# Reordering of the main-bank slots in the SSD scan (score, gate and transpose order across PE, ACT and DVE)

A Trainium2 kernel in raw Bass, reviewed for correctness before it was run.

## The reference

~~~python
import math
import jax, jax.numpy as jnp
from jax import lax
import numpy as np
D_MODEL = 1024
BATCH = 1
SEQ = 1024
DEPTH = 1
POOL_WINDOWS = (2, 4, 8, 16)
POOL_GROUPS = len(POOL_WINDOWS)
POOL_WIDTH = D_MODEL
POOL_GROUP_DIM = POOL_WIDTH // POOL_GROUPS
SSM_EXPAND = 2
SSM_INNER = SSM_EXPAND * D_MODEL
SSM_HEAD_DIM = 64
SSM_HEADS = SSM_INNER // SSM_HEAD_DIM
SSM_GROUPS = 8
SSM_HEADS_PER_GROUP = SSM_HEADS // SSM_GROUPS
SSM_STATE = 128
SSM_CONV = 4
SSM_CHUNK = 128
SSM_CONV_DIM = SSM_INNER + 2 * SSM_GROUPS * SSM_STATE
SSM_NORM_GROUP = SSM_INNER // SSM_GROUPS
N_BRANCHES = 2
SPLITS = (
    POOL_WIDTH,
    POOL_WIDTH + SSM_INNER,
    POOL_WIDTH + SSM_INNER + SSM_CONV_DIM,
    POOL_WIDTH + SSM_INNER + SSM_CONV_DIM + SSM_HEADS,
    POOL_WIDTH + SSM_INNER + SSM_CONV_DIM + SSM_HEADS + D_MODEL,
)
IN_COLS = POOL_WIDTH + SSM_INNER + SSM_CONV_DIM + SSM_HEADS + N_BRANCHES * D_MODEL
PEER_HEADS = 8
PEER_KEYS = 128
PEER_EXPERTS = PEER_KEYS * PEER_KEYS
PEER_QUERY = 256
PEER_HALF = PEER_QUERY // 2
PEER_TOPK = 16
PEER_BLOCK = 128
DN_ALPHA = (2.0 * DEPTH) ** 0.25
DN_BETA = (8.0 * DEPTH) ** -0.25
LN_EPS = 1e-5
RMS_EPS = 1e-5
kernel_name = "hybrid_pool_ssd_peer_deepnorm"
def layer_norm(x, g, b):
    xf = x.astype(jnp.float32)
    mu = jnp.mean(xf, axis=-1, keepdims=True)
    xc = xf - mu
    var = jnp.mean(xc * xc, axis=-1, keepdims=True)
    return (xc * lax.rsqrt(var + LN_EPS) * g.astype(jnp.float32) + b.astype(jnp.float32)).astype(x.dtype)
def pool_mixer(u, pool_w, pool_scale):
    b, l, _ = u.shape
    uf = u.astype(jnp.float32).reshape(b, l, POOL_GROUPS, POOL_GROUP_DIM)
    cs = jnp.cumsum(uf, axis=1)
    pos = jnp.arange(1, l + 1, dtype=jnp.float32)
    means = []
    for gi, w in enumerate(POOL_WINDOWS):
        c = cs[:, :, gi]
        lagged = jnp.pad(c, ((0, 0), (w, 0), (0, 0)))[:, :l]
        count = jnp.minimum(pos, float(w))[None, :, None]
        means.append((c - lagged) / count)
    pooled = jnp.stack(means, axis=2) - uf
    mixed = jnp.einsum('blgc,gcd->blgd', pooled, pool_w.astype(jnp.float32))
    return (mixed.reshape(b, l, POOL_WIDTH) * pool_scale.astype(jnp.float32)).astype(u.dtype)
def causal_depthwise_conv(v, w, bias):
    out = lax.conv_general_dilated(
        v, w[:, None, :], window_strides=(1,), padding=[(SSM_CONV - 1, 0)],
        dimension_numbers=('NWC', 'WIO', 'NWC'), feature_group_count=v.shape[-1])
    return out + bias
def seg_decay(acum):
    q = acum.shape[-1]
    mask = jnp.tril(jnp.ones((q, q), dtype=bool))
    diff = acum[..., :, None] - acum[..., None, :]
    return jnp.exp(jnp.where(mask, diff, -jnp.inf))
def ssd_scan(x, dt, a, bmat, cmat):
    b, l = x.shape[0], x.shape[1]
    nc = l // SSM_CHUNK
    G, R, P, N, Q = SSM_GROUPS, SSM_HEADS_PER_GROUP, SSM_HEAD_DIM, SSM_STATE, SSM_CHUNK
    xd = (x.astype(jnp.float32) * dt[..., None]).reshape(b, nc, Q, G, R, P)
    adt = (dt * a).reshape(b, nc, Q, G, R)
    acum = jnp.cumsum(adt, axis=2).transpose(0, 1, 3, 4, 2)
    bc = bmat.astype(jnp.float32).reshape(b, nc, Q, G, N)
    cc = cmat.astype(jnp.float32).reshape(b, nc, Q, G, N)
    lmat = seg_decay(acum)
    cb = jnp.einsum('bclgn,bcsgn->bcgls', cc, bc)
    y_diag = jnp.einsum('bcgls,bcgrls,bcsgrp->bclgrp', cb, lmat, xd)
    decay_states = jnp.exp(acum[..., -1:] - acum)
    states = jnp.einsum('bclgn,bcgrl,bclgrp->bcgrpn', bc, decay_states, xd)
    chunk_decay = jnp.exp(acum[..., -1])
    def step(h, inp):
        st, dc = inp
        return h * dc[..., None, None] + st, h
    h0 = jnp.zeros((b, G, R, P, N), jnp.float32)
    _, prev = lax.scan(step, h0, (jnp.moveaxis(states, 1, 0), jnp.moveaxis(chunk_decay, 1, 0)))
    prev = jnp.moveaxis(prev, 0, 1)
    y_off = jnp.einsum('bclgn,bcgrpn,bcgrl->bclgrp', cc, prev, jnp.exp(acum))
    return (y_diag + y_off).reshape(b, l, SSM_HEADS, P)
def ssm_mixer(z, xbc, dt_raw, conv_w, conv_b, dt_bias, a_log, d_skip, norm_w, out_w):
    b, l, _ = z.shape
    xbc = jax.nn.silu(causal_depthwise_conv(xbc, conv_w, conv_b))
    xs = xbc[..., :SSM_INNER].reshape(b, l, SSM_HEADS, SSM_HEAD_DIM)
    bm = xbc[..., SSM_INNER:SSM_INNER + SSM_GROUPS * SSM_STATE].reshape(b, l, SSM_GROUPS, SSM_STATE)
    cm = xbc[..., SSM_INNER + SSM_GROUPS * SSM_STATE:].reshape(b, l, SSM_GROUPS, SSM_STATE)
    dt = jax.nn.softplus(dt_raw.astype(jnp.float32) + dt_bias.astype(jnp.float32))
    a = -jnp.exp(a_log.astype(jnp.float32))
    y = ssd_scan(xs, dt, a, bm, cm)
    y = y + d_skip.astype(jnp.float32)[:, None] * xs.astype(jnp.float32)
    y = y.reshape(b, l, SSM_INNER) * jax.nn.silu(z.astype(jnp.float32))
    yg = y.reshape(b, l, SSM_GROUPS, SSM_NORM_GROUP)
    yg = yg * lax.rsqrt(jnp.mean(yg * yg, axis=-1, keepdims=True) + RMS_EPS)
    y = (yg.reshape(b, l, SSM_INNER) * norm_w.astype(jnp.float32)).astype(z.dtype)
    return y @ out_w
def peer(x, w_q, sub_keys, expert_u, expert_v):
    b, l, d = x.shape
    t = b * l
    xt = x.reshape(t, d)
    q = (xt @ w_q).reshape(t, PEER_HEADS, 2, PEER_HALF).astype(jnp.float32)
    s = jnp.einsum('thkc,knc->thkn', q, sub_keys.astype(jnp.float32))
    top_s, top_i = lax.top_k(s, PEER_TOPK)
    cand_s = top_s[:, :, 0, :, None] + top_s[:, :, 1, None, :]
    cand_i = top_i[:, :, 0, :, None] * PEER_KEYS + top_i[:, :, 1, None, :]
    best_s, best_pos = lax.top_k(cand_s.reshape(t, PEER_HEADS, PEER_TOPK * PEER_TOPK), PEER_TOPK)
    expert_idx = jnp.take_along_axis(cand_i.reshape(t, PEER_HEADS, PEER_TOPK * PEER_TOPK), best_pos, axis=-1)
    gate = jax.nn.softmax(best_s, axis=-1)
    nb = t // PEER_BLOCK
    def block(args):
        xb, ib, gb = args
        h = jnp.einsum('td,thkd->thk', xb, expert_u[ib])
        act = (jax.nn.gelu(h.astype(jnp.float32), approximate=False) * gb).astype(xb.dtype)
        return jnp.einsum('thk,thkd->td', act, expert_v[ib])
    out = lax.map(block, (xt.reshape(nb, PEER_BLOCK, d),
                          expert_idx.reshape(nb, PEER_BLOCK, PEER_HEADS, PEER_TOPK),
                          gate.reshape(nb, PEER_BLOCK, PEER_HEADS, PEER_TOPK)))
    return out.reshape(b, l, d)
def setup_inputs(seed: int = 0) -> dict:
    key = jax.random.key(seed)
    ks = jax.random.split(key, 20)
    f32 = jnp.float32
    nrm = lambda k, shape, scale: jax.random.normal(k, shape, f32) * scale
    dt0 = jnp.exp(jax.random.uniform(ks[6], (DEPTH, SSM_HEADS), f32)
                  * (math.log(0.1) - math.log(0.001)) + math.log(0.001))
    return {
        "x": nrm(ks[0], (BATCH, SEQ, D_MODEL), 1.0),
        "w_in": nrm(ks[1], (DEPTH, D_MODEL, IN_COLS), D_MODEL ** -0.5),
        "pool_w": nrm(ks[2], (DEPTH, POOL_GROUPS, POOL_GROUP_DIM, POOL_GROUP_DIM), POOL_GROUP_DIM ** -0.5),
        "pool_scale": 1.0 + nrm(ks[3], (DEPTH, POOL_WIDTH), 0.02),
        "conv_w": nrm(ks[4], (DEPTH, SSM_CONV, SSM_CONV_DIM), SSM_CONV ** -0.5),
        "conv_b": nrm(ks[5], (DEPTH, SSM_CONV_DIM), 0.02),
        "dt_bias": dt0 + jnp.log(-jnp.expm1(-dt0)),
        "a_log": jnp.log(jax.random.uniform(ks[7], (DEPTH, SSM_HEADS), f32, 1.0, 16.0)),
        "d_skip": 1.0 + nrm(ks[8], (DEPTH, SSM_HEADS), 0.02),
        "ssm_norm_w": 1.0 + nrm(ks[9], (DEPTH, SSM_INNER), 0.02),
        "ssm_out": nrm(ks[10], (DEPTH, SSM_INNER, D_MODEL), SSM_INNER ** -0.5),
        "w_out": nrm(ks[11], (DEPTH, D_MODEL, D_MODEL), D_MODEL ** -0.5 * DN_BETA),
        "ln1_g": 1.0 + nrm(ks[12], (DEPTH, D_MODEL), 0.02),
        "ln1_b": nrm(ks[13], (DEPTH, D_MODEL), 0.02),
        "w_q": nrm(ks[14], (DEPTH, D_MODEL, PEER_HEADS * PEER_QUERY), D_MODEL ** -0.5),
        "sub_keys": nrm(ks[15], (DEPTH, 2, PEER_KEYS, PEER_HALF), PEER_HALF ** -0.5),
        "expert_u": nrm(ks[16], (DEPTH, PEER_EXPERTS, D_MODEL), D_MODEL ** -0.5),
        "expert_v": nrm(ks[17], (DEPTH, PEER_EXPERTS, D_MODEL), DN_BETA),
        "ln2_g": 1.0 + nrm(ks[18], (DEPTH, D_MODEL), 0.02),
        "ln2_b": nrm(ks[19], (DEPTH, D_MODEL), 0.02),
    }
def reference(x, w_in, pool_w, pool_scale, conv_w, conv_b, dt_bias, a_log, d_skip, ssm_norm_w,
              ssm_out, w_out, ln1_g, ln1_b, w_q, sub_keys, expert_u, expert_v, ln2_g, ln2_b):
    h = x
    for i in range(DEPTH):
        proj = h @ w_in[i]
        pool_in, z, xbc, dt_raw, g_pool, g_ssm = jnp.split(proj, SPLITS, axis=-1)
        a_out = pool_mixer(pool_in, pool_w[i], pool_scale[i])
        m_out = ssm_mixer(z, xbc, dt_raw, conv_w[i], conv_b[i], dt_bias[i], a_log[i],
                          d_skip[i], ssm_norm_w[i], ssm_out[i])
        merged = jax.nn.sigmoid(g_pool) * a_out + jax.nn.sigmoid(g_ssm) * m_out
        h = layer_norm(DN_ALPHA * h + merged @ w_out[i], ln1_g[i], ln1_b[i])
        h = layer_norm(DN_ALPHA * h + peer(h, w_q[i], sub_keys[i], expert_u[i], expert_v[i]),
                       ln2_g[i], ln2_b[i])
    return h
_drawn_inputs = setup_inputs
def setup_inputs(seed=0):
    import zlib
    import numpy as np
    out = dict(_drawn_inputs(seed))
    spreads = {}
    factors = {'pool_scale': 3.237, 'd_skip': 3.517, 'ssm_norm_w': 2.791, 'ln2_g': 2.907, 'ln2_b': 2.842}
    for name, (base, spread) in spreads.items():
        noise = np.random.default_rng([zlib.crc32(name.encode()), seed]).standard_normal(out[name].shape)
        drawn = base * np.exp(spread * noise) if base else spread * noise
        out[name] = __import__('jax').numpy.asarray(drawn.astype(out[name].dtype))
    for name, factor in factors.items():
        out[name] = (out[name] * factor).astype(out[name].dtype)
    return out
~~~

## The kernel before

This version passed the check below.

Parts that the change does not touch are left out, as marked.

~~~python
from contextlib import ExitStack
import concourse.bass as bass
from concourse import mybir
ALU = mybir.AluOpType
ACT = mybir.ActivationFunctionType
AX = mybir.AxisListType
F32 = mybir.dt.float32
I32 = mybir.dt.int32
U32 = mybir.dt.uint32
BF16 = mybir.dt.bfloat16
ds = bass.ds
P = 128
SEQ = 1024
D = 1024
KD = D // P
T = 256
NT = T // P
CHUNK = (1, 1, 2, 2, 2)
NC = len(CHUNK)
TILES = SEQ // P
FIRST = [sum(CHUNK[:c]) for c in range(NC + 1)]
WINDOWS = (2, 4, 8, 16)
HALO = 16
INNER = 2 * D
HEADS = 32
HD = 64
GROUPS = 8
HG = HEADS // GROUPS
GW = HG * HD
TAPS = 4
PH = 8
KEYS = 128
TOPK = 16
UNITS = NT * PH
CANDIDATES = ((1, 0, 0, 8), (1, 1, 0, 4), (0, 0, 2, 6), (0, 1, 2, 2),
              (1, 0, 8, 8), (1, 1, 4, 4), (0, 0, 8, 8), (0, 1, 4, 4), (1, 2, 2, 3), (0, 2, 3, 2), (1, 3, 3, 1))
FIRST_CAND = sum(n for _, _, _, n in CANDIDATES[:4])
NCAND = sum(n for _, _, _, n in CANDIDATES)
EXPERTS = KEYS * KEYS
ALPHA = 2.0 ** 0.25
EPS = 1e-5
NEG = -1e30
LOWEST = -3.4028234663852886e38
RING = 4
AJ = 4
BA, BC, BW, BD = 8 * AJ, 12, 4, 8
BLOCKS = BA + BC + BW + BD
MA, MC, MW, MD = 12, 8, 4, 8
TA, TW, TD = 12, 4, 8
ROWS = 12
DIAGS = 8
HALF = P // 2
LEAD = 28
PAIRED = 800
GROUP = 4
LEAD2 = 7
WIDE = 10
AHEAD = 5
TILE = PH * TOPK
PAIRS = TILES * TILE
WIDTHS = ((128, 28, 16, 42, 24), (40, 6, 6, 12, 12), (88, 16, 10, 34, 32), (124, 26, 16, 40, 38), (128, 28, 16, 42, 42))
EARLY = 24
BEGIN = [EARLY + sum(map(sum, WIDTHS[1:c])) - (0 if c else sum(WIDTHS[0])) for c in range(NC)]
END = EARLY + sum(map(sum, WIDTHS[1:]))
PA, PC, PW, PD = 32, 7, 16, 42
ATC = AJ * PA
ATW = ATC + 4 * PC
ATD = ATW + PW
EDGES = (0, ATC, ATW, ATD, ATD + PD, ATD + 2 * PD)
def step(c, off):
    stage = max(n for n in range(5) if EDGES[n] <= max(off, 0))
    length = EDGES[stage + 1] - EDGES[stage]
    return BEGIN[c] + sum(WIDTHS[c][:stage]) + (off - EDGES[stage]) * WIDTHS[c][stage] // length
def position(p):
    c = max(c for c in range(NC) if BEGIN[c] <= p)
    at = p - BEGIN[c]
    for stage, width in enumerate(WIDTHS[c]):
        if at < width:
            return c, EDGES[stage] + at * (EDGES[stage + 1] - EDGES[stage]) // width
        at -= width
def step_of_v(q):
    if q >= PAIRED:
        return q + LEAD2
    return min(q + LEAD, PAIRED)
DECAYS = (7, 8, 10, 11)
CONV = (0, 1, 3, 4)
FILL = 3
def made_main(c, m):
    if CHUNK[c] == NT:
        return True
    if m < AJ * MA:
        return m % MA not in DECAYS[2:]
    return not AJ * MA + MC + 2 <= m < AJ * MA + MC + 4
def made_turn(c, m):
    if m < AJ * TA:
        return not (c < FILL and m % TA in CONV or CHUNK[c] < NT and m % TA in (6, 9))
    return CHUNK[c] == NT or not AJ * TA + 2 <= m < AJ * TA + 4
def ordinals(made, n):
    table, total = [], 0
    for c in range(NC):
        table.append([])
        for m in range(n):
            table[c].append(total)
            total += made(c, m)
    return table + [[total]]
MAIN_AT = ordinals(made_main, AJ * MA + MC + MW + MD)
TURN_AT = ordinals(made_turn, AJ * TA + TW + TD)
# ... lines 108 to 122 left out
SHARES = ((0.0, 0.0, 0.0, 0.0), (0.3, 0.7, 1.0, 1.0), (0.3, 0.7, 1.0, 1.0), (0.8, 0.8, 1.0, 1.0), (0.8, 0.8, 1.0, 1.0))
def assign_rows():
    on_pe, due = [], 0.0
    for q in range(PAIRS):
        due += share_of_pe(step_of_v(q))
        edge = not 4 <= q % TILE < TILE - 3
        on_pe.append(due >= 1 and not edge)
        if on_pe[-1]:
            due -= 1
        elif edge:
            due = min(due, 1.0)
    order, count = [], {True: 0, False: 0}
    at = 0
    for p in range(PAIRED + 1):
        steps = [(0, p)] if p < PAIRED else []
        while at < PAIRED and step_of_v(at) == p:
            steps.append((1, at))
            at += 1
        for table, q in steps:
            by_pe = table == 1 and on_pe[q]
            count[by_pe] += 1
            order.append((table, q, by_pe, count[by_pe]))
# ... lines 145 to 149 left out
SETTLE = 6
def spans_of_bank():
    found = []
    for c in range(NC):
# ... lines 154 to 156 left out
        while p < end:
            stop = min(end, (p // TILE + 1) * TILE)
            if stop - p > SETTLE:
                found.append((c, first, p, stop))
# ... lines 161 to 163 left out
BANKED = spans_of_bank()
ON_PE, ORDER, BOTH = assign_rows()
PLACE = {(table, q): n for n, (table, q, _, _) in enumerate(ORDER)}
SCAN_ROWS, ZY_ROWS = 3, 2
GUESTS = SCAN_ROWS + ZY_ROWS
ENTER, LEAVE = 8, 4
# ... lines 170 to 175 left out
def assign_buffers():
    used, place_of, before, entry = {}, [], [], {}
    for n in range(len(ORDER)):
        p = step_of(n)
        free = list(range(ROWS))
        for g in range(GUESTS):
            for c in range(NC):
                begin, end = guest_span(c, g)
                if begin <= p < end:
                    free.append(ROWS + g)
                    front = c
        b = min(free, key=lambda b: used[b][-1] if b in used else b - 1000)
        before.append(used[b][-1] if b in used else None)
        place_of.append((b, len(used.setdefault(b, []))))
        used[b].append(n)
        if b >= ROWS and (front, b - ROWS) not in entry:
            entry[front, b - ROWS] = n
    return place_of, before, {n: (c, g) for (c, g), n in entry.items()}, used
BUFFER_OF, BEFORE, ENTRY, USED = assign_buffers()
def guests_done(c, by_pe, first, last):
    spans = [range(*guest_span(c, g)) for g in range(GUESTS)]
    return max([ORDER[n][3] for g in range(first, last) for n in USED[ROWS + g]
                if step_of(n) in spans[g] and ORDER[n][2] == by_pe], default=0)
PE_ORDER = [q for q in range(PAIRS) if ON_PE[q]]
PE_NUMBER = {q: n for n, q in enumerate(PE_ORDER)}
def build(nc, x, xt, wblocks, wdt, poolw, pscale, convw, convb, dtb, alog, dskip, normw,
          ln1g, ln1b, ln2g, ln2b, subkt, eu, ev, euv, out):
    with ExitStack() as ctx:
        def sb(name, shape, dt=F32):
            return ctx.enter_context(nc.sbuf_tensor(name, shape, dt))
        def pb(name):
            return ctx.enter_context(nc.psum_tensor(name, [P, 512], F32))
        def sem(name):
            return ctx.enter_context(nc.semaphore(name))
        main = pb("main0"), pb("main1")
        turn = pb("turn0"), pb("turn1")
        hbank = ctx.enter_context(nc.psum_tensor("hbank", [P, D], F32))
# ... lines 213 to 245 left out
        BT, CT = sb("BT", [P, 2, T]), sb("CT", [P, 2, T])
# ... lines 247 to 263 left out
        NTH = NT * HEADS
# ... lines 265 to 306 left out
        BOTHS = len(both)
# ... lines 308 to 350 left out
        BANKS = 2
        TURNED = 10
        STATE = 1
        NCONST = 10
# ... lines 355 to 371 left out
        def scans(c, j, s):
            return 2 * AJ * FIRST[c] + 2 * CHUNK[c] * j + s
        def emptied(eng, c, m):
            eng.wait_ge(main_free, mains(c, m) + BANKS)
        def unturned(eng, c, m):
# ... lines 377 to 397 left out
        def _(sp):
            def load_blocks(c, b):
                for r in range(RING):
                    sp.wait_ge(block_done, c * BLOCKS + b + r + 1)
                    sp.dma_start(ring[r][:, :, :], wblocks[ds(b + r, 1), :, :].rearrange("o p (k n) -> (o p) k n", k=KD)
                                 ).then_inc(w_ready[r], 16)
# ... lines 404 to 412 left out
            def load_xt(c):
                sp.dma_start(xT[:, :, 0:CHUNK[c] * P], xt[:, :, ds(FIRST[c] * P, CHUNK[c] * P)]).then_inc(xt_ready, 16)
            def superchunk(c):
                for j in range(AJ):
# ... lines 417 to 430 left out
                for m in range(2):
                    load_blocks(c, BA + 8 + m * 4)
                sp.wait_ge(block_done, c * BLOCKS + BA + BC + RING)
            def rest(c):
                for m in range(2):
# ... lines 436 to 444 left out
        def _(pool):
# ... lines 446 to 478 left out
            for n, (q, _, _) in enumerate(BOTH):
                (c, _, u), k = where(q), q % TOPK
                r = n % BOTHS
                if n == 0:
                    pool.wait_ge(block_done, NC * BLOCKS + RING)
                    pool.wait_ge(idx_ready, NC * 2)
                if n == RING + 4:
# ... lines 486 to 497 left out
        def _(pe):
            def block_in(c, turns, n):
                pe.wait_ge(w_ready[n % RING], (c * (BLOCKS // RING) + turns + n // RING + 1) * 16)
                return ring[n % RING]
            def bank(c, m, n):
                pe.wait_ge(main_free, mains(c, m + n) + 1)
                return main[mains(c, m + n) % BANKS]
# ... lines 505 to 507 left out
            def channels(c, dst_, w, src):
# ... lines 509 to 513 left out
                return last
            def tokens(c, dst_, w, src):
                for t in range(CHUNK[c]):
                    for k in range(KD):
# ... lines 518 to 528 left out
            def dt_sums(c):
# ... lines 530 to 532 left out
                pe.matmul(stbank[:, 384:384 + nth], ones[:, :], adt[:, 0:nth], start=True, stop=True).then_inc(acum_ready, 1)
            def scan_scores(c, j, s):
                t, gg = s // 2, s % 2
                lbank = bank(c, j * MA, DECAYS[s])
# ... lines 537 to 543 left out
            def scan_outputs(c, j, s):
# ... lines 545 to 550 left out
                if s == 0:
                    pe.wait_ge(ddiag_ready, c * AJ + j + 1)
                pe.matmul(ybank[:, GW:2 * GW], CT[:, gg, t * P:(t + 1) * P],
                          state[:, ds(j * 2 * GW + gg * GW, GW)], start=True, stop=False, skip_group_check=True)
                for ct in range(2):
                    pe.matmul(ybank[:, ct * P:(ct + 1) * P], xs[:, 2 * gg + ct, t * P:(t + 1) * P],
# ... lines 557 to 562 left out
                pe.wait_ge(st_used, n + STATE)
                pe.matmul(stbank[:, 0:GW], btok[:, t, gg * P:(gg + 1) * P], xdd[:, s % 2, :],
                          start=True, stop=True).then_inc(st_ready, 1)
            def convolve(c, j, n):
# ... lines 567 to 574 left out
            def sum_row(q):
# ... lines 576 to 578 left out
                first = q == PE_ORDER[0] or PE_ORDER[n - 1] // TILE < t
                if first and t:
                    pe.wait_ge(vsum_read, t)
                pe.wait_ge(vdiag_ready, n + 1)
# ... lines 583 to 591 left out
            def until(p):
                nonlocal at
                while at < PAIRS and step_of_v(at) < p:
                    if ON_PE[at]:
                        sum_row(at)
                    at += 1
            def ahead(c, j):
                return 2 if j and CHUNK[c] == NT else 0
            def block_ahead(c, j, n):
                if n >= ahead(c, j):
                    return
                channels(c, bank(c, j * MA, n), block_in(c, j * (8 // RING), n), xT).then_inc(block_done, 1)
            def front_a1(c, j, blocks):
                o = place(c, j * PA)
                tc = CHUNK[c] * P
                for n in blocks:
# ... lines 608 to 610 left out
                    w = block_in(c, j * (8 // RING), n)
                    dst_ = bank(c, j * MA, n)
                    (tokens if n == 6 else channels)(c, dst_, w, xT).then_inc(block_done, 1)
                    if n >= 3 and c >= FILL:
                        convolve(c, j, n - 3)
                    if n == 4:
# ... lines 617 to 624 left out
            def front_a2(c, j):
                o = place(c, j * PA)
                nt = CHUNK[c]
                until(o(19))
                if c >= FILL:
                    unturned(pe, c, j * TA + 2)
                else:
                    pe.wait_ge(conv_out, (c * AJ + j) * 4 + 2)
                for t in range(nt):
                    dst_ = turn_bank(c, j * TA, 5 + t)
                    for ct in range(4):
                        last = pe.transpose(dst_[:, ct * P:(ct + 1) * P], xs[:, ct, t * P:(t + 1) * P], ident[:, :])
                    last.then_inc(turn_ready, 1)
                if c >= FILL:
                    unturned(pe, c, j * TA + 5)
                else:
                    pe.wait_ge(conv_out, (c * AJ + j) * 4 + 4)
                dst_ = turn_bank(c, j * TA, 7)
                for t in range(nt):
                    for ct in range(2):
                        last = pe.transpose(dst_[:, t * 256 + ct * P:t * 256 + (ct + 1) * P],
                                            BT[:, ct, t * P:(t + 1) * P], ident[:, :])
                last.then_inc(turn_ready, 1)
                for t in range(nt):
                    dst_ = turn_bank(c, j * TA, 8 + t)
                    for gg in range(2):
                        last = pe.matmul(dst_[:, gg * P:(gg + 1) * P], BT[:, gg, t * P:(t + 1) * P],
                                         CT[:, gg, t * P:(t + 1) * P], start=True, stop=True)
                    last.then_inc(turn_ready, 1)
                pe.wait_ge(adtc_ready, c * AJ + j + 1)
                unturned(pe, c, j * TA + 8)
                scan_scores(c, j, 0)
                for s in range(2 * nt):
                    if s < 2 * nt - 1:
                        scan_scores(c, j, s + 1)
                    if j + 1 < AJ and s >= 2:
                        block_ahead(c, j + 1, s - 2)
                    until(o((22, 25, 28, 30)[s]))
                    if c and j == 0 and s == 0:
                        pe.wait_ge(row_free, number(0, BEGIN[c] - 1))
                    scan_outputs(c, j, s)
                    if s == 0:
                        w = block_in(c, j * (8 // RING), 7)
                        tokens(c, bank(c, j * MA, 9), w, xT).then_inc(block_done, 1)
            def front_a3(c, j):
                until(step(c, (j + 1) * PA + 3))
                pe.wait_ge(yn_ready, c * AJ + j + 1)
                for gg in range(2):
                    dst_ = turn_bank(c, j * TA, 10 + gg)
                    for ct in range(2):
                        for t in range(CHUNK[c]):
                            last = pe.transpose(dst_[:, (ct * CHUNK[c] + t) * P:(ct * CHUNK[c] + t + 1) * P],
                                                yg[:, t, gg * GW + ct * P:gg * GW + (ct + 1) * P], ident[:, :])
                    last.then_inc(turn_ready, 1)
            def front_pair(c, q):
                o = place(c, ATC + q * PC)
                until(o(0))
                w = block_in(c, BA // RING, 3 * q)
                dst_ = bank(c, AJ * MA, 2 * q)
                channels(c, dst_, w, xT).then_inc(block_done, 1)
                if q == 0:
                    front_a3(c, AJ - 1)
                    unturned(pe, c, AJ * TA)
                until(o(3))
                lo, hi = block_in(c, BA // RING, 3 * q + 1), block_in(c, BA // RING, 3 * q + 2)
                dst_ = bank(c, AJ * MA, 2 * q + 1)
                tc = CHUNK[c] * P
                for ct in range(2):
                    for k in range(2 * KD):
                        last = pe.matmul(dst_[:, ct * tc:(ct + 1) * tc], (lo, hi)[k // KD][:, k % KD, ct * P:(ct + 1) * P],
                                         yT[:, k, 0:tc], start=(k == 0), stop=(k == 2 * KD - 1))
                last.then_inc(block_done, 2)
            def front_w(c):
                o = place(c, ATW)
                pe.wait_ge(pair_merged, (c + 1) * 4)
                for t in range(CHUNK[c]):
                    for half in range(2):
                        until(o(4 * t + 2 * half))
                        dst_ = bank(c, AJ * MA + MC, 2 * t + half)
                        for n in range(2):
                            w = block_in(c, (BA + BC) // RING, 2 * half + n)
# ... lines 706 to 709 left out
                    if t == CHUNK[c] - 1:
                        pe.wait_ge(w_made, 2 * FIRST[c + 1])
                        pe.sem_inc(block_done, BW)
                until(o(8))
                if c + 1 < NC:
# ... lines 715 to 725 left out
            def front_d(c):
                def query(i, hh):
                    w = block_in(c, (BA + BC + BW) // RING + i, hh)
                    dst_ = bank(c, AJ * MA + MC + MW + i * 4, hh)
                    channels(c, dst_, w, hT).then_inc(block_done, 1)
                def score(i, hh):
                    emptied(pe, c, AJ * MA + MC + MW + i * 4 + hh + 1)
                    dst_ = turn_bank(c, AJ * TA + TW + i * 4, hh)
                    for t in range(CHUNK[c]):
# ... lines 735 to 763 left out
                query(1, 0)
                until(o(-6))
                query(1, 1)
                until(o(-4))
                score(1, 0)
                until(o(-3))
                query(1, 2)
                until(o(-1))
                score(1, 1)
                until(o(1))
                query(1, 3)
                until(o(4))
                score(1, 2)
                until(o(8))
                score(1, 3)
                until(o(PD))
            pe.sem_inc(block_done, RING)
            pe.sem_inc(turn_ready, TURNED)
            pe.wait_ge(xt_ready, 16)
            for c in range(NC):
                for j in range(AJ):
                    front_a1(c, j, range(3 if j else 2))
                    if j:
                        front_a3(c, j - 1)
                    if c == 0 and j == 0:
                        pe.wait_ge(const_dma, 16 * NCONST)
                        pe.wait_ge(const_made, 11)
                        pe.wait_ge(dve_ready, 1)
                        dt_product(0)
                        front_a1(c, j, range(2, 3))
                        dt_sums(0)
                        front_a1(c, j, range(3, 7))
                    else:
                        front_a1(c, j, range(3 if j else 2, 7))
                    front_a2(c, j)
                for q in range(4):
                    front_pair(c, q)
                front_w(c)
                front_d(c)
            until(PAIRS + LEAD2)
        @block.scalar
        def _(act):
            def filled(c, blocks, m):
                act.wait_ge(block_done, c * BLOCKS + blocks + RING)
                return main[mains(c, m) % BANKS]
            def turned(c, m, n):
                act.wait_ge(turn_ready, turns(c, m + n) + 1 + TURNED)
                return turn[turns(c, m + n) % BANKS]
            def silu_conv(c, j, n):
                tc = CHUNK[c] * P
                dst_ = (xs[:, 0:2, 0:tc], xs[:, 2:4, 0:tc], BT[:, :, 0:tc], CT[:, :, 0:tc])[n]
                if c < FILL:
                    act.wait_ge(conv_sum, (c * AJ + j) * 4 + n + 1)
                    for ct in range(2):
                        last = act.activation(dst_[:, ct, :], dst_[:, ct, :], ACT.Silu,
# ... lines 819 to 834 left out
            def raw_conv(c, j, n):
                tc = CHUNK[c] * P
                src = filled(c, j * 8 + n + 3, j * MA + n + 2)[:, 0:2 * tc].rearrange("p (a t) -> p a t", a=2)
                tail = ctail[:, ds(j * 8 + n * 2, 2), :]
                last = act.copy(craw[:, n % 2, :, 3:3 + tc], src)
# ... lines 840 to 896 left out
            def until(p):
                nonlocal at
                for o in range(at, p):
                    for n, (_, first, begin, _) in enumerate(BANKED):
                        if not first and o == begin - SETTLE + 1:
                            bank_h(n)
                    g, k = divmod(o - 18, TOPK)
                    if k == 0 and 0 <= g < PAIRED // TOPK - 1:
                        gelu(g * TOPK, TOPK)
                    if o < PAIRED:
                        if 0 <= o + AHEAD - LEAD and ON_PE[o + AHEAD - LEAD]:
                            diagonal(o + AHEAD - LEAD)
                    elif o == PAIRED:
# ... lines 910 to 913 left out
                    else:
                        if o % GROUP == 0 and o <= PAIRS:
                            gelu(o - GROUP, GROUP)
                        if PAIRED <= o + 1 - LEAD2 < PAIRS and ON_PE[o + 1 - LEAD2]:
                            diagonal(o + 1 - LEAD2)
                    for t in range(TILES):
                        if o == step_of_v((t + 1) * TILE - 1) + 4:
                            tile_std(t)
                        if o == step_of_v((t + 1) * TILE - 1) + 9:
                            tile_out(t)
                at = max(at, p)
            def front_a1(c, j):
                o = place(c, j * PA)
                until(o(2))
                tc = CHUNK[c] * P
                src = filled(c, j * 8 + 1, j * MA)[:, 0:2 * tc].rearrange("p (a t) -> p a t", a=2)
                tail = ptail[:, ds(j * 2, 2), :]
                if c and j == 0:
                    act.wait_ge(row_free, guests_done(c - 1, False, 0, GUESTS))
                    if guests_done(c - 1, True, 0, GUESTS):
                        act.wait_ge(row_free_pe, guests_done(c - 1, True, 0, GUESTS))
                act.copy(praw[:, :, HALO:HALO + tc], src).then_inc(main_free, 1)
                act.copy(praw[:, :, 0:HALO], tail)
                act.drain()
                act.copy(tail, praw[:, :, tc:tc + HALO]).then_inc(pool_raw, 1)
                until(o(4))
                src = filled(c, j * 8 + 2, j * MA + 1)[:, 0:2 * tc].rearrange("p (a t) -> p a t", a=2)
                act.activation(gps[:, :, 0:tc], src, ACT.Sigmoid).then_inc(main_free, 1)
                if c == 0 and j == 0:
                    front_dt(0, 0)
                    front_dt(0, 1)
                until(o(6))
                raw_conv(c, j, 0)
                if c == 0 and j == 0:
                    front_dt(0, 2)
                conv_weights(c, j, 0)
                if j:
                    turned_y(c, j - 1)
                until(o(9))
                raw_conv(c, j, 1)
                silu_conv(c, j, 0)
                conv_weights(c, j, 1)
            def silu_z(c, j, g):
                nt = CHUNK[c]
                src = filled(c, j * 8 + 7 + g, j * MA + 6 + 3 * g)[:, 0:nt * GW].rearrange("p (t n) -> p t n", t=nt)
                act.activation(zs[:, 0:nt, g * GW:(g + 1) * GW], src, ACT.Silu).then_inc(main_free, 1)
            def front_a2(c, j):
                o = place(c, j * PA)
                nt, tc = CHUNK[c], CHUNK[c] * P
                until(o(12))
                raw_conv(c, j, 2)
                silu_conv(c, j, 1)
                conv_weights(c, j, 2)
                src = turned(c, j * TA, 2)
                for ct in range(2):
                    last = act.activation(asb[:, ct, 0:tc], src[:, ct * tc:(ct + 1) * tc], ACT.Copy,
                                          scale=psc[:, ds(j * 2 + ct, 1)])
                last.then_inc(turn_free, 1)
                until(o(15))
                raw_conv(c, j, 3)
                silu_conv(c, j, 2)
                conv_weights(c, j, 3)
                for ct in range(4):
                    last = act.activation(ddiag[:, ct, :], ident[:, :], ACT.Copy, scale=dsk[:, ds(j * 4 + ct, 1)])
                last.then_inc(ddiag_ready, 1)
                until(o(18))
                silu_z(c, j, 0)
                silu_conv(c, j, 3)
                for t in range(nt):
                    act.copy(xtok[:, t, :], turned(c, j * TA, 5 + t)[:, :]).then_inc(turn_free, 1)
                act.copy(btok[:, 0:nt, :], turned(c, j * TA, 7)[:, 0:nt * 256].rearrange("p (t n) -> p t n", t=nt)
                         ).then_inc(turn_free, 1)
                until(o(20))
                for t in range(nt):
                    act.copy(cbs[:, 2 * t:2 * t + 2, :],
                             turned(c, j * TA, 8 + t)[:, 0:2 * P].rearrange("p (g l) -> p g l", g=2)).then_inc(turn_free, 1)
            def decays(c, j, s):
                n = scans(c, j, s)
                act.wait_ge(l_ready, n + 1)
                act.wait_ge(m_done, n + 1)
                t, gg = s // 2, s % 2
                lbank = main[mains(c, j * MA + DECAYS[s]) % BANKS]
                for h in range(HG):
                    last = act.activation(lexp[:, s % 2, h, :], lbank[:, h * P:(h + 1) * P], ACT.Exp,
                                          bias=nacum[:, ds(t * HEADS + j * 2 * HG + gg * HG + h, 1)])
                last.then_inc(main_free, 1)
            def front_a3(c, j):
                o = place(c, j * PA)
                steps = 2 * CHUNK[c]
                for s in range(steps):
                    until(o((20, 21, 23, 26)[s]))
                    decays(c, j, s)
                    if s == 1:
                        silu_z(c, j, 1)
                until(o(30))
                for s in range(steps):
                    act.wait_ge(gated, scans(c, j, s) + 1)
                    act.activation(yT[:, j * 4 + s, 0:GW], yg[:, s // 2, (s % 2) * GW:(s % 2 + 1) * GW], ACT.Square,
                                   accum_out=rms[:, s:s + 1])
                act.drain()
                act.activation(rms[:, 0:steps], rms[:, 0:steps], ACT.Sqrt, bias=eps[:, :], scale=1.0 / GW
                               ).then_inc(rms_sqrt, 1)
                act.wait_ge(rms_rstd, c * AJ + j + 1)
                for s in range(steps):
                    y = yg[:, s // 2, (s % 2) * GW:(s % 2 + 1) * GW]
                    last = act.activation(y, y, ACT.Copy, scale=rmsr[:, s:s + 1])
                last.then_inc(yn_ready, 1)
            def turned_y(c, j):
                tc = CHUNK[c] * P
                for gg in range(2):
                    src = turned(c, j * TA, 10 + gg)
                    for ct in range(2):
                        k = j * 4 + gg * 2 + ct
                        last = act.activation(yT[:, ds(k, 1), 0:tc], src[:, ct * tc:(ct + 1) * tc].unsqueeze(1), ACT.Copy,
                                              scale=nw[:, ds(k, 1)])
                    last.then_inc(turn_free, 1)
            def front_pair(c, q):
# ... lines 1031 to 1035 left out
                flat = lexp[:, q % 2, :, :].rearrange("p a b -> p (a b)")[:, 0:n]
                act.activation(flat, filled(c, BA + 3 * q + 1, AJ * MA + 2 * q)[:, 0:n], ACT.Sigmoid).then_inc(main_free, 1)
                if q == 0:
                    turned_y(c, AJ - 1)
                until(o(5))
                flat = mm[:, q % 2, :, :].rearrange("p a b -> p (a b)")[:, 0:n]
                act.copy(flat, filled(c, BA + 3 * q + 3, AJ * MA + 2 * q + 1)[:, 0:n]).then_inc(main_free, 1)
            def front_w(c):
                o = place(c, ATW)
                if c >= 2:
                    act.wait_ge(row_free, number(0, FIRST[c - 1] * TILE - 1))
                for t in range(CHUNK[c]):
                    for half in range(2):
                        until(o(3 + 4 * t + half))
                        act.wait_ge(w_made, 2 * (FIRST[c] + t) + half + 1)
                        src = main[mains(c, AJ * MA + MC + 2 * t + half) % BANKS]
                        act.copy(hb[c % 2][:, t, half * 512:(half + 1) * 512], src[:, :]).then_inc(main_free, 1)
                    until(o((6, 11)[t]))
# ... lines 1054 to 1060 left out
            def front_d(c):
                def query(i, hh):
                    tc = CHUNK[c] * P
                    src = filled(c, BA + BC + BW + i * 4 + hh + 1, AJ * MA + MC + MW + i * 4 + hh
                                 )[:, 0:2 * tc].rearrange("p (a t) -> p a t", a=2)
                    act.copy(qT[:, hh % 2, :, 0:tc], src).then_inc(main_free, 1)
# ... lines 1067 to 1084 left out
                for n, (of, first, _, _) in enumerate(BANKED):
                    if of == c and first:
                        bank_h(n)
                score(0, 0)
# ... lines 1089 to 1138 left out
        def _(dve):
            def front_dt(c):
# ... lines 1141 to 1149 left out
                dve.drain()
                dve.tensor_tensor(e, v, u, ALU.min).then_inc(dt_abs, 1)
                yield
                dve.wait_ge(dt_exp, c + 1)
# ... lines 1154 to 1167 left out
                dve.drain()
                dve.tensor_tensor(ad.rearrange("p (t h) -> p t h", t=nt), dt.rearrange("p (t h) -> p t h", t=nt),
                                  a_s[:, :].unsqueeze(1).to_broadcast([P, nt, HEADS]), ALU.mult).then_inc(adt_ready, 1)
                yield
                dve.wait_ge(acum_ready, c + 1)
# ... lines 1173 to 1179 left out
            def pooling(c, j, first):
                dve.wait_ge(pool_raw, c * AJ + j + 1)
                if c and j == 0 and guests_done(c - 1, True, 0, GUESTS):
                    dve.wait_ge(row_free_pe, guests_done(c - 1, True, 0, GUESTS))
                tc = CHUNK[c] * P
                E = HALO + tc
# ... lines 1186 to 1228 left out
            def scan_pre(c, j, s):
                t, gg = s // 2, s % 2
                n = scans(c, j, s)
                xv = xtok[:, t, gg * GW:(gg + 1) * GW].rearrange("p (h d) -> p h d", h=HG)
                dve.tensor_tensor(xd[:, s % 2, :].rearrange("p (h d) -> p h d", h=HG), xv,
                                  spread(heads(dt_, t, j, gg), HD), ALU.mult)
                dve.tensor_tensor(xdd[:, s % 2, :].rearrange("p (h d) -> p h d", h=HG), xv,
                                  spread(heads(dst, t, j, gg), HD), ALU.mult)
                yield
                emptied(dve, c, j * MA + DECAYS[s] + 1)
                dve.tensor_tensor(mm[:, s % 2, :, :], lexp[:, s % 2, :, :],
                                  cbs[:, s, :].unsqueeze(1).to_broadcast([P, HG, P]), ALU.mult).then_inc(m_done, 1)
                yield
            def scan_post(c, j, s):
                t, gg = s // 2, s % 2
                n = scans(c, j, s)
                y3 = yt1[:, :].rearrange("p (h d) -> p h d", h=HG)
                dve.drain()
                st = state[:, ds(j * 2 * GW + gg * GW, GW)]
                dve.wait_ge(y_ready, n + 1)
                dve.tensor_tensor(y3, ybank[:, GW:2 * GW].rearrange("p (h d) -> p h d", h=HG),
                                  spread(heads(eacum, t, j, gg), HD), ALU.mult)
                dve.tensor_tensor(st.rearrange("p (h d) -> p h d", h=HG), st.rearrange("p (h d) -> p h d", h=HG),
                                  spread(heads(cdec, t, j, gg), HD), ALU.mult)
                dve.drain()
                dve.tensor_tensor(yt1[:, :], yt1[:, :], ybank[:, 0:GW], ALU.add).then_inc(y_free, 1)
                dve.wait_ge(st_ready, n + 1)
                dve.tensor_tensor(st, st, stbank[:, 0:GW], ALU.add).then_inc(st_used, 1)
                yield
                dve.drain()
                y = yg[:, t, gg * GW:(gg + 1) * GW]
                if s == 1:
                    emptied(dve, c, j * MA + 10)
                dve.tensor_tensor(y, yt1[:, :], zs[:, t, gg * GW:(gg + 1) * GW], ALU.mult).then_inc(gated, 1)
                yield
            def rms_scale(c, j):
                steps = 2 * CHUNK[c]
                yield
                dve.wait_ge(rms_sqrt, c * AJ + j + 1)
                dve.reciprocal(rmsr[:, 0:steps], rms[:, 0:steps]).then_inc(rms_rstd, 1)
                yield
            def scan(c, j):
                unturned(dve, c, j * TA + 8)
                yield from scan_pre(c, j, 0)
                steps = 2 * CHUNK[c]
                for s in range(steps):
                    if s < steps - 1:
                        yield from scan_pre(c, j, s + 1)
                    yield from scan_post(c, j, s)
                yield from rms_scale(c, j)
            def front_pair(c, q):
                tc = CHUNK[c] * P
                g, m = (a[:, q % 2, :, :].rearrange("p a b -> p (a b)")[:, 0:2 * tc].rearrange("p (a t) -> p a t", a=2)
                        for a in (lexp, mm))
                dst_ = merged[:, 2 * q:2 * q + 2, 0:tc]
                emptied(dve, c, AJ * MA + 2 * q + 2)
                dve.tensor_tensor(m, m, g, ALU.mult)
                dve.drain()
                dve.tensor_tensor(dst_, dst_, m, ALU.add).then_inc(pair_merged, 1)
                yield
            def front_w(c):
                for t in range(CHUNK[c]):
                    emptied(dve, c, AJ * MA + MC + 2 * t + 2)
                    if t == 0:
                        dve.wait_ge(xres_ready, (c + 1) * 48)
# ... lines 1294 to 1315 left out
            def side_topk(c, i, hh):
                nt = CHUNK[c]
                unturned(dve, c, AJ * TA + TW + i * 4 + hh + 1)
                dve.memset(bsum, 0.0)
                for t in range(nt):
                    u = hh * nt + t
                    s = [ssb[:, hh % 2, t * 2 + side, :] for side in range(2)]
                    for side in range(2):
# ... lines 1324 to 1509 left out
            def until(p):
# ... lines 1511 to 1513 left out
                at = max(at, p)
            def weave(p, front, steps):
                nonlocal at
                start, done = at, 0
# ... lines 1518 to 1585 left out
_OUT = (1, SEQ, D)
def kernel(**inputs):
# ... lines 1588 to 1633 left out
    args = [nc.dram_tensor(k, v.shape, mybir.dt.from_np(v.dtype), kind="ExternalInput").ap() for k, v in arrays.items()]
    args.append(nc.dram_tensor("h_out", (SEQ, D), F32, kind="ExternalOutput").ap())
# ... lines 1636 to 1639 left out
~~~

## The change

In two-tile chunks the change lets PE issue the decay scores of the third scan step right after the first step's outputs, ahead of the second gate projection. ACT can then exponentiate those scores without waiting behind the gate's SiLU. The slot tables `DECAYS` and `GATES` are renumbered so that PE, ACT and DVE agree on the new order. The transposes of the previous group's normalised y, and their evacuation by ACT, also move ahead of the first convolution block.

~~~diff
--- before.py
+++ after.py
@@ -81,9 +81,10 @@
 def step_of_v(q):
     if q >= PAIRED:
         return q + LEAD2
     return min(q + LEAD, PAIRED)
-DECAYS = (7, 8, 10, 11)
+DECAYS = (7, 8, 9, 11)
+GATES = (6, 10)
 CONV = (0, 1, 3, 4)
 FILL = 3
 def made_main(c, m):
     if CHUNK[c] == NT:
@@ -654,19 +655,21 @@
                 pe.wait_ge(adtc_ready, c * AJ + j + 1)
                 unturned(pe, c, j * TA + 8)
                 scan_scores(c, j, 0)
                 for s in range(2 * nt):
-                    if s < 2 * nt - 1:
+                    if s < 2 * nt - 1 and s != 1:
                         scan_scores(c, j, s + 1)
                     if j + 1 < AJ and s >= 2:
                         block_ahead(c, j + 1, s - 2)
                     until(o((22, 25, 28, 30)[s]))
                     if c and j == 0 and s == 0:
                         pe.wait_ge(row_free, number(0, BEGIN[c] - 1))
                     scan_outputs(c, j, s)
                     if s == 0:
+                        if nt > 1:
+                            scan_scores(c, j, 2)
                         w = block_in(c, j * (8 // RING), 7)
-                        tokens(c, bank(c, j * MA, 9), w, xT).then_inc(block_done, 1)
+                        tokens(c, bank(c, j * MA, GATES[1]), w, xT).then_inc(block_done, 1)
             def front_a3(c, j):
                 until(step(c, (j + 1) * PA + 3))
                 pe.wait_ge(yn_ready, c * AJ + j + 1)
                 for gg in range(2):
@@ -781,9 +784,9 @@
             pe.sem_inc(turn_ready, TURNED)
             pe.wait_ge(xt_ready, 16)
             for c in range(NC):
                 for j in range(AJ):
-                    front_a1(c, j, range(3 if j else 2))
+                    front_a1(c, j, range(2))
                     if j:
                         front_a3(c, j - 1)
                     if c == 0 and j == 0:
                         pe.wait_ge(const_dma, 16 * NCONST)
@@ -793,9 +796,9 @@
                         front_a1(c, j, range(2, 3))
                         dt_sums(0)
                         front_a1(c, j, range(3, 7))
                     else:
-                        front_a1(c, j, range(3 if j else 2, 7))
+                        front_a1(c, j, range(2, 7))
                     front_a2(c, j)
                 for q in range(4):
                     front_pair(c, q)
                 front_w(c)
@@ -938,25 +941,26 @@
                 act.copy(tail, praw[:, :, tc:tc + HALO]).then_inc(pool_raw, 1)
                 until(o(4))
                 src = filled(c, j * 8 + 2, j * MA + 1)[:, 0:2 * tc].rearrange("p (a t) -> p a t", a=2)
                 act.activation(gps[:, :, 0:tc], src, ACT.Sigmoid).then_inc(main_free, 1)
+                if j:
+                    until(o(5))
+                    turned_y(c, j - 1)
                 if c == 0 and j == 0:
                     front_dt(0, 0)
                     front_dt(0, 1)
                 until(o(6))
                 raw_conv(c, j, 0)
                 if c == 0 and j == 0:
                     front_dt(0, 2)
                 conv_weights(c, j, 0)
-                if j:
-                    turned_y(c, j - 1)
                 until(o(9))
                 raw_conv(c, j, 1)
                 silu_conv(c, j, 0)
                 conv_weights(c, j, 1)
             def silu_z(c, j, g):
                 nt = CHUNK[c]
-                src = filled(c, j * 8 + 7 + g, j * MA + 6 + 3 * g)[:, 0:nt * GW].rearrange("p (t n) -> p t n", t=nt)
+                src = filled(c, j * 8 + 7 + g, j * MA + GATES[g])[:, 0:nt * GW].rearrange("p (t n) -> p t n", t=nt)
                 act.activation(zs[:, 0:nt, g * GW:(g + 1) * GW], src, ACT.Silu).then_inc(main_free, 1)
             def front_a2(c, j):
                 o = place(c, j * PA)
                 nt, tc = CHUNK[c], CHUNK[c] * P
@@ -1002,9 +1006,9 @@
                 steps = 2 * CHUNK[c]
                 for s in range(steps):
                     until(o((20, 21, 23, 26)[s]))
                     decays(c, j, s)
-                    if s == 1:
+                    if s == min(2, steps - 1):
                         silu_z(c, j, 1)
                 until(o(30))
                 for s in range(steps):
                     act.wait_ge(gated, scans(c, j, s) + 1)
@@ -1257,9 +1261,9 @@
                 yield
                 dve.drain()
                 y = yg[:, t, gg * GW:(gg + 1) * GW]
                 if s == 1:
-                    emptied(dve, c, j * MA + 10)
+                    emptied(dve, c, j * MA + GATES[1] + 1)
                 dve.tensor_tensor(y, yt1[:, :], zs[:, t, gg * GW:(gg + 1) * GW], ALU.mult).then_inc(gated, 1)
                 yield
             def rms_scale(c, j):
                 steps = 2 * CHUNK[c]
~~~

## The check

The check is the build for the chip, then a run in the instruction-level simulator with its race detector on. The run must end, and the outputs must be finite and agree with the reference within bounds. The ways it can end:

A. it passes
B. a data race: two accesses to the same memory (SBUF, PSUM or DRAM) that nothing orders, a PSUM bank conflict among them
C. a semaphore race: a wait that different increments can meet, or an increment or clear that is not ordered with a wait and can change what the wait sees
D. deadlock or hang: instructions wait on each other for ever, whether the build finds the cycle, the simulator stops, or the run times out
E. NaN or inf turns up in an output or on the way
F. wrong values: finite, but they differ from the reference by more than the check allows
G. a read of memory that was never written or still holds another tile's data, or an access out of bounds
H. the build refuses the kernel: no space, an operand or instruction that the hardware rules do not allow, or a check of the builder such as low-precision accumulation
I. the chip stops the program with an error

## The review, before the run

**Main-bank order (highest risk).** Two PSUM banks rotate by ordinal. `bank` waits for `mains+1` and `emptied` for `mains+BANKS`. The scheme holds only if PE fills and ACT frees slots in ascending order.
- PE, two tiles: blocks 0..6 take slots 0..6, then `scan_scores` 0 and 1 take 7 and 8. After `scan_outputs(0)`, `scan_scores(c, j, 2)` takes 9 and the gate takes 10. At s=2, scores 3 take 11 and `block_ahead` takes the next group's 0; at s=3 it takes 1. The order ascends. `s != 1` prevents scores 2 being issued twice.
- ACT, two tiles: `decays` 0, 1, 2 free 7, 8, 9. Then `s == min(2, steps - 1)` puts `silu_z(1)` on slot 10, and `decays(3)` frees 11. This is the same order.
- One tile: `made_main` drops `DECAYS[2:]` = (9, 11). The made slots are 0..8 and 10, so the gate has ordinal 9 in its group. PE issues 7, 8, 10; ACT frees 7, 8, then 10, because min(2, 1) = 1.

**DVE waits.**
- `scan_pre(s)` waits `DECAYS[s] + 1`. For s=2 that is slot 10, so everything through 9 is freed. For s=3 it is slot 12, the next group's slot 0, which the table covers.
- `zs` second half: previously `scan_pre(2)` also implied that the gate was finished; now it does not. `scan_post(1)` carries its own wait, `emptied(dve, c, j * MA + GATES[1] + 1)`, which is slot 11 and so covers slot 10. With one tile, slot 11 is unmade and its ordinal still counts slot 10. Step 3 runs later on DVE, and step 2 reads the first half.
- Overwriting `zs` for the next group: ACT already waited on `gated` for every step of the previous group.

**Deadlock, worked through.**
- Scores 2 need slot 7 freed; `scan_outputs(0)` already depends on that through `mm`.
- Gate slot 10 needs slot 8, which is `decays(1)` at ACT step o(21). It needs scores 1 and an older `m_done`, both available.
- `decays(2)` needs `l_ready` from scores 2, issued before PE's `until(o(25))`, and `m_done` of step 0, which `scan_pre(0)` gives.
- Scores 3 need slot 9, which is `decays(2)`; PE does not have to act again for that.
- `scan_post(1)` needs `silu_z(1)`, which follows `decays(2)`. DVE's preceding `scan_pre(2)` waits on `decays(2)` already, so no new cycle appears.
- `block_ahead` 0 needs slot 10 and `block_ahead` 1 needs slot 11. Both are freed without later PE work.

**Transposes of y.** PE now runs blocks 0 and 1, `front_a3(c, j - 1)`, then blocks 2..6. ACT runs slots 0 and 1, `turned_y(c, j - 1)`, then `raw_conv(0)`. Turn slots 10 and 11 still precede the next group's convolution and pooling slots on both engines. `yn_ready` needs only the previous group's `gated` and `rms_rstd`, never block 2. ACT waits at o(5) while PE needs rows only below o(3). Their diagonals are issued `AHEAD = 5` steps earlier, so they exist.

**Buffers.**
- `xd`, `xdd` and `mm` are double-buffered. DVE's `scan_post(0)` waits `y_ready` and `st_ready` before `scan_pre(2)` overwrites parity 0.
- `lexp` is guarded by `m_done`.
- `yg` reuse is ordered by PE program order and `y_ready`.
- `yT` is written by `turned_y` only after the transposes, which follow the Squares through `yn_ready`.

**Counts.** `l_ready` rises in order 0, 1, 2, 3. `block_done` counts the gate (block 8 of the group) before `block_ahead`, matching `filled(c, j * 8 + 7 + g, ...)`. The visible `main_free` increments all come from ACT. DVE yields are unchanged, so the weave is too.

**Numerics.** The arithmetic, shapes and operands are the same.

**Least trusted place.** The `zs` handover after the gate moved behind `decays(2)`, together with any hard-coded slot number in unshown lines. Every visible user of slots 9 to 11 was converted.

A 87%, B 4%, C 1%, D 5%, E 0.5%, F 1.5%, G 0.5%, H 0.5%, I 0%.
Forecast: A

## The result

The version passed the check.

## An earlier try

An earlier version of this change failed with a data race:

~~~text
PsumBankConflict: PSUM bank conflict (core 0): PE WRITE(main1) and the earlier Activation READ(main1) both use PSUM bank 1, partitions 0-31, and nothing orders them: the earlier instruction is Activation instruction #661 and engine PE is only synchronized with Activation instructions through #660. Two engines may not access one 2048-byte PSUM bank within the same 32-partition quadrant at the same time, reads included and whether or not their bytes overlap (here partitions 0-127 on Activation and 0-127 on PE): the bank is one single-ported RAM per partition and the hardware does not arbitrate. On trn2 the NEFF runs to completion and NRT reports TRAINIUM_NC_ERROR_TYPE_PSUM_COLLISION (NRT_EXEC_COMPLETED_WITH_ERR, code 1004), a colliding read can return corrupted data and a colliding Activation or DVE write is mostly dropped; measured for every pairing of a PE write, an Activation read or write and a DVE read or write in one block, clean across quadrants and across banks. Order the two with a semaphore wait, or put them on different banks. (neuron-cc's scheduler fences such pairs, in a pass concourse does not run; Tile serializes the accesses to each PSUM bank.)
[cut]
~~~

From that version to this one:

~~~diff
--- before.py
+++ after.py
@@ -76,19 +76,20 @@
     at = p - BEGIN[c]
     for stage, width in enumerate(WIDTHS[c]):
         if at < width:
             return c, EDGES[stage] + at * (EDGES[stage + 1] - EDGES[stage]) // width
         at -= width
 def step_of_v(q):
     if q >= PAIRED:
         return q + LEAD2
     return min(q + LEAD, PAIRED)
-DECAYS = (7, 8, 10, 11)
+DECAYS = (7, 8, 9, 11)
+GATES = (6, 10)
 CONV = (0, 1, 3, 4)
 FILL = 3
 def made_main(c, m):
     if CHUNK[c] == NT:
         return True
     if m < AJ * MA:
         return m % MA not in DECAYS[2:]
     return not AJ * MA + MC + 2 <= m < AJ * MA + MC + 4
 def made_turn(c, m):
@@ -649,29 +650,31 @@
                     dst_ = turn_bank(c, j * TA, 8 + t)
                     for gg in range(2):
                         last = pe.matmul(dst_[:, gg * P:(gg + 1) * P], BT[:, gg, t * P:(t + 1) * P],
                                          CT[:, gg, t * P:(t + 1) * P], start=True, stop=True)
                     last.then_inc(turn_ready, 1)
                 pe.wait_ge(adtc_ready, c * AJ + j + 1)
                 unturned(pe, c, j * TA + 8)
                 scan_scores(c, j, 0)
                 for s in range(2 * nt):
-                    if s < 2 * nt - 1:
+                    if s < 2 * nt - 1 and s != 1:
                         scan_scores(c, j, s + 1)
                     if j + 1 < AJ and s >= 2:
                         block_ahead(c, j + 1, s - 2)
                     until(o((22, 25, 28, 30)[s]))
                     if c and j == 0 and s == 0:
                         pe.wait_ge(row_free, number(0, BEGIN[c] - 1))
                     scan_outputs(c, j, s)
                     if s == 0:
+                        if nt > 1:
+                            scan_scores(c, j, 2)
                         w = block_in(c, j * (8 // RING), 7)
-                        tokens(c, bank(c, j * MA, 9), w, xT).then_inc(block_done, 1)
+                        tokens(c, bank(c, j * MA, GATES[1]), w, xT).then_inc(block_done, 1)
             def front_a3(c, j):
                 until(step(c, (j + 1) * PA + 3))
                 pe.wait_ge(yn_ready, c * AJ + j + 1)
                 for gg in range(2):
                     dst_ = turn_bank(c, j * TA, 10 + gg)
                     for ct in range(2):
                         for t in range(CHUNK[c]):
                             last = pe.transpose(dst_[:, (ct * CHUNK[c] + t) * P:(ct * CHUNK[c] + t + 1) * P],
                                                 yg[:, t, gg * GW + ct * P:gg * GW + (ct + 1) * P], ident[:, :])
@@ -950,19 +953,19 @@
                 if c == 0 and j == 0:
                     front_dt(0, 2)
                 conv_weights(c, j, 0)
                 until(o(9))
                 raw_conv(c, j, 1)
                 silu_conv(c, j, 0)
                 conv_weights(c, j, 1)
             def silu_z(c, j, g):
                 nt = CHUNK[c]
-                src = filled(c, j * 8 + 7 + g, j * MA + 6 + 3 * g)[:, 0:nt * GW].rearrange("p (t n) -> p t n", t=nt)
+                src = filled(c, j * 8 + 7 + g, j * MA + GATES[g])[:, 0:nt * GW].rearrange("p (t n) -> p t n", t=nt)
                 act.activation(zs[:, 0:nt, g * GW:(g + 1) * GW], src, ACT.Silu).then_inc(main_free, 1)
             def front_a2(c, j):
                 o = place(c, j * PA)
                 nt, tc = CHUNK[c], CHUNK[c] * P
                 until(o(12))
                 raw_conv(c, j, 2)
                 silu_conv(c, j, 1)
                 conv_weights(c, j, 2)
                 src = turned(c, j * TA, 2)
@@ -1253,19 +1256,19 @@
                                   spread(heads(cdec, t, j, gg), HD), ALU.mult)
                 dve.drain()
                 dve.tensor_tensor(yt1[:, :], yt1[:, :], ybank[:, 0:GW], ALU.add).then_inc(y_free, 1)
                 dve.wait_ge(st_ready, n + 1)
                 dve.tensor_tensor(st, st, stbank[:, 0:GW], ALU.add).then_inc(st_used, 1)
                 yield
                 dve.drain()
                 y = yg[:, t, gg * GW:(gg + 1) * GW]
                 if s == 1:
-                    emptied(dve, c, j * MA + 10)
+                    emptied(dve, c, j * MA + GATES[1] + 1)
                 dve.tensor_tensor(y, yt1[:, :], zs[:, t, gg * GW:(gg + 1) * GW], ALU.mult).then_inc(gated, 1)
                 yield
             def rms_scale(c, j):
                 steps = 2 * CHUNK[c]
                 yield
                 dve.wait_ge(rms_sqrt, c * AJ + j + 1)
                 dve.reciprocal(rmsr[:, 0:steps], rms[:, 0:steps]).then_inc(rms_rstd, 1)
                 yield
             def scan(c, j):
~~~

## Which parts matter

Each of these was run through the same check:

- the change without its part at lines 658 to 668 (from `if s < 2 * nt - 1:`) of the kernel before: gave wrong values ("output 0 (1, 1024, 1024): relative error 4.953e-01 (under 2e-2 is asked for); farthest at (0, 828, 388): -4.259948253631592 for 4.321147441864014")
- the change without its part at lines 785 to 797 (from `front_a1(c, j, range(3 if j else 2))`) of the kernel before: passed the check

## Why

**Slot order in the two main banks.** `main_free` is only a count. `emptied` waits for `mains(c, m) + BANKS`, while `bank` waits for `mains(c, m + n) + 1`. Read together, and taking the start value to be two (its line is left out), PE may fill a slot once the count covers every slot up to two before it. This is true of the bank only if ACT frees slots in numeric order.

In a two-tile group PE now fills 7, 8 (scores 0 and 1), 9 (`scan_scores(c, j, 2)`), 10 (`GATES[1]`) and 11. ACT frees 7, 8, 9 through `decays`, then 10 through `if s == min(2, steps - 1): silu_z(c, j, 1)`, then 11. The two orders agree.

**The earlier try shows the slip.** It already had the moved `silu_z`, since the diff to this version does not touch that line, but it kept `DECAYS = (7, 8, 10, 11)` and the gate in slot 9. PE filled 7, 8, 9, 10, 11, while ACT freed 7, 8, 10, 9, 11.

The increment of `decays(2)` for slot 10 was counted as the release of slot 9. PE could then write slot 11, in the same bank, while `silu_z` still read the gate there. The message fits: the read is #661 and PE was synchronised only through #660.

The bank fits too. A one-tile chunk skips two slots in each of four groups and two in the `MW` range, so chunk totals stay even. If `mains` looks up `MAIN_AT`, slots 9 and 11 have odd ordinals and lie in `main1`. One-tile groups kept their old ACT order there, because min(2, 1) is 1. The message does not name the trip.

**The PE part cannot be left out.** Without it PE put the gate in literal slot 9 and then scores 2 in `DECAYS[2]`, also 9, after the same wait. Nothing filled slot 10. `silu_z` read slot 10's bank, last filled by the scores of step 1 in slot 8.

Every access stayed ordered, so the run gave finite wrong values (relative error 4.953e-01) and no race. In one-tile chunks slot 9 is unmade and shares the ordinal of slot 10, so they should have stayed right. The farthest row, 828, lies in tile 6, the first tile of the last two-tile chunk.

**The second gate half of `zs`.** `scan_post(1)` waits `emptied(dve, c, j * MA + GATES[1] + 1)`, which covers slot 10. The old literal 10 would cover only through slot 9 with two tiles and through slot 8 with one, so DVE could read `zs` before the SiLU wrote it (not run).

**One-tile chunks.** `min(2, steps - 1)` gives 1. A plain `s == 2` would never read or free the gate there, and the rotation would stall (not run).

**Cycles.** In ACT order `decays(2)` now precedes `silu_z(1)`. It needs scores 2, which PE issues before the gate, and the release of the `lexp` buffer by step 0, which DVE gives before its wait on the gate.

**Transposes of y.** ACT runs slots 0 and 1, `turned_y(c, j - 1)`, then `raw_conv(0)`. PE's `front_a3` must therefore come before any PE wait on slot 2. Block 2 needs only slot 0, so both `range(2)` and the old `range(3 if j else 2)` are sound. The run without that part passed. Five blocks first would need slot 2 freed, which sits behind `turned_y`, and would hang (not run).

**Not settled.** No run takes back the `turned_y` move, the `min(2, steps - 1)` condition or the DVE wait alone. The definition of `mains` and most of the body of `scan_scores` are left out. No timing is shown, so any gain in speed is open.

## On a chip

No chip run is shown. The Trainium skill's page "PSUM — Partial Sum Buffer" says the hardware does not arbitrate a bank and quadrant shared by two engines, so on a chip the same semaphore waits (for the main-bank slots of the scan, `main_free` for reuse, `block_done` and `l_ready` for the fills) must carry the exclusion that the race detector accepted. Whether the new order is any faster there rests on nothing shown.

## The review in hindsight

The forecast was right. The deciding step was to list PE's fills and ACT's releases side by side: "Then `s == min(2, steps - 1)` puts `silu_z(1)` on slot 10, and `decays(3)` frees 11. This is the same order." The earlier try failed in exactly that comparison, with the same program order on ACT, the old slot numbers and the old PE order. The run without the PE part confirms that the slot numbers on PE must move together with the tables.

The claim that "`yn_ready` needs only the previous group's `gated` and `rms_rstd`, never block 2" agrees with the final version, which puts `front_a3` ahead of block 2 and passed. The run without the `range(2)` part issues block 2 first, so it does not test the claim.

One point of emphasis: the least trusted place was named as the `zs` handover together with hard-coded slot numbers in unshown lines, although the review itself put the bank order under the highest risk. Both shown failures came from a disagreement between PE and ACT over slot order or slot numbers, in lines that are shown.

## What to carry to other kernels

Where a single counter releases rotating PSUM banks, list the fill order and the release order slot by slot for every chunk size whenever either engine's order changes. One release out of turn is counted for another slot, and the result can be a bank conflict. Look also for slot numbers written as literals: a stale one can leave every access ordered and yet make a reader take another slot's data; here no race was reported and the comparison with the reference revealed it.
